# A change to a kernel

A Trainium2 kernel in raw Bass. Each change is traced through the code before it is run; then its result is given, and at the end why.

## The inputs

From the reference program:

~~~python
D_MODEL = 2048
BATCH = 1
SEQ = 256
DEPTH = 2
CHUNK = 64
Q_BLOCK = 128
NORM_EPS = 1e-6
A_HEADS = 8
A_HEAD_DIM = 128
IDX_HEADS = 16
IDX_DIM = 64
TOPK_MAX = 256
POOL_WINDOWS = (2, 4, 8, 16)
POOL_GROUP = 256
POOL_WIDTH = POOL_GROUP * len(POOL_WINDOWS)
C_HEADS = 8
Q_LORA = 512
KV_LORA = 256
QK_NOPE = 128
QK_ROPE = 64
V_HEAD = 128
ROPE_THETA = 10000.0
LRU_WIDTH = 1024
LRU_BLOCKS = 8
LRU_CONV = 4
LRU_C = 8.0
D_FF = 4096
FFN_CONV = 3
A_WIDTH = A_HEADS * A_HEAD_DIM
AB_IN = 3 * A_WIDTH + IDX_HEADS * IDX_DIM + IDX_DIM + IDX_HEADS + POOL_WIDTH
AB_OUT = A_WIDTH + POOL_WIDTH
CD_IN = Q_LORA + KV_LORA + QK_ROPE + 2 * LRU_WIDTH
CD_OUT = C_HEADS * V_HEAD + LRU_WIDTH
N_EVEN = (DEPTH + 1) // 2
N_ODD = DEPTH // 2
D_MIX = D_MODEL
N_GROUPS = 4
GROUP_W = D_MIX // N_GROUPS
HEAD_DIM = 128
N_HEADS = GROUP_W // HEAD_DIM
DIFF_QK_DIM = HEAD_DIM // 2
MOBA_BLOCK = 256
MOBA_TOPK = 3
MOBA_Q_CHUNK = 64
GLA_DK = HEAD_DIM // 2
GLA_DV = HEAD_DIM
GLA_RANK = 16
def setup_inputs(seed=0):
    out = dict(first_inputs(seed))
    for name, value in second_inputs(seed + 1).items():
        if name != "x":
            out[name + "_2"] = value
    return out
def setup_inputs(seed=0):
    import zlib
    import numpy as np
    out = dict(_drawn_inputs(seed))
    spreads = {}
    factors = {'q_norm_g': 4.454,
     'kv_norm_g': 3.309,
     'lru_ba': 5.176,
     'norm_g_2': 4.965,
     'fox_fb_2': 64.0,
     'diff_lam_2': 8.0,
     'diff_norm_g_2': 8.0,
     'gla_ba_2': 7.293,
     'gla_norm_g_2': 8.0,
     'final_norm_g_2': 7.681}
    for name, (base, spread) in spreads.items():
        noise = np.random.default_rng([zlib.crc32(name.encode()), seed]).standard_normal(out[name].shape)
        drawn = base * np.exp(spread * noise) if base else spread * noise
        out[name] = jnp.asarray(drawn.astype(out[name].dtype))
    for name, factor in factors.items():
        out[name] = (out[name] * factor).astype(out[name].dtype)
    return out
~~~

## The kernel

This version passes the check below. Parts that the changes do not touch are left out, as marked.

~~~python
import concourse.bass as bass
from concourse import mybir
from contextlib import ExitStack
import numpy as np
P = 128
T = 256
KT = 16
D_MODEL = KT * P
UB = 8
RAW = 4
SPLIT = 4
BANKS = 4
# ... lines 13 to 25 left out
    at, out = 0, {}
# ... lines 27 to 49 left out
        self.post_norm = post_norm
# ... lines 51 to 54 left out
        self.last_heads = last_heads
        self.hybrid = hybrid
        self.last_gate = last_gate
        self.finish = finish
def program(nc, xT, pos, w, vec, tab, out, n_units):
# ... lines 60 to 62 left out
    with ctx:
# ... lines 64 to 69 left out
        H = sb("H", [P, 2, KT, T], f32r)
        HHI, HLO = H[:, 0], H[:, 1]
        with nc.sbuf_tensor("MR", [P, KT, T], f32r) as MR:
            pass
        M = sb("M", [P, KT, T])
# ... lines 75 to 81 left out
        RS = sb("RS", [P, T])
        BANK = [ctx.enter_context(nc.psum_tensor(f"BANK{b}", [P, 512], f32)) for b in range(8)]
        sems = {}
        def sem(name):
            if name not in sems:
                sems[name] = ctx.enter_context(nc.semaphore(name))
            return sems[name]
        def vcol(name, c):
            return V[:, bass.ds(c + VO[name], 1)]
        def tcol(name, n, at=0):
            return TB[:, TO[name] + at:TO[name] + at + n]
        ident, ones = tcol("ident", P), tcol("ones", P)
        def step_no(counts, name, n=1):
            counts[name] = counts.get(name, 0) + n
            return counts[name]
# ... lines 97 to 107 left out
        RUN_LRU = Run(16, UB, "f", "LRU", "part")
# ... lines 109 to 194 left out
        def head_small(what, h, at, n=1):
# ... lines 196 to 202 left out
        def small(at, n=1):
# ... lines 204 to 211 left out
        def short_wait(eng, c, r, u0, m):
            if r.ends_unit(m):
                eng.wait_ge(sem("unit_used"), u0 + (r.last(m) + 1) * r.blocks // UB)
# ... lines 215 to 234 left out
        GATES = (("gla", 0, 4), ("fox", 0, 4), ("diff", 0, 4), ("moba", 0, 2), ("moba", 2, 4))
# ... lines 236 to 245 left out
        def lru_halves(k):
            return BIGR[:, CD_A + k, :], BIGR[:, CD_YG + k, :]
# ... lines 248 to 266 left out
        def tick(c):
            if c.get("side"):
                next(c["side"], None)
        def drain_side(c):
            for _ in c["side"]:
                pass
            c["side"] = None
# ... lines 274 to 300 left out
            for m in range(full * BANKS, r.n):
                step(m // BANKS, m % BANKS)
        first = sum(r.n for r in (RUN_INDEX, RUN_U, RUN_Q, POOL_RUN, RUN_K, RUN_V, RUN_POOLED, RUN_HEADS))
# ... lines 304 to 313 stand in the diff
            for _ in parts:
                pass
        def begin(c, units, outputs):
            at = c.get("unit", 0), c.get("output", 0)
            c["unit"], c["output"] = at[0] + units, at[1] + outputs
# ... lines 319 to 323 left out
        def _(sp):
            for u in range(RAW):
                sp.dma_start(RING[u][:, :], w[u]).then_inc(sem(f"loaded{u}"), 16)
            with sp.Fori(1, n_units // RAW) as i:
                for s in range(RAW):
                    sp.wait_ge(sem("lo_done"), i * RAW + s - (RAW - 1))
                    sp.dma_start(RING[s][:, :], w[i * RAW + s]).then_inc(sem(f"loaded{s}"), 16)
            for u in range(n_units // RAW * RAW, n_units):
                sp.wait_ge(sem("lo_done"), u - (RAW - 1))
                sp.dma_start(RING[u % RAW][:, :], w[u]).then_inc(sem(f"loaded{u % RAW}"), 16)
            sp.wait_ge(sem("lo_done"), n_units)
            for part, (k, n) in enumerate(FINAL):
                sp.wait_ge(sem("final"), part + 1)
                sp.dma_start(out[:, k:k + n, :], M[:, k:k + n, :]).then_inc(sem("stored"), 16)
            sp.wait_ge(sem("stored"), 16 * len(FINAL))
        @block.tensor
        def _(pe):
            c = {}
            mm = nc.tensor.matmul
            def product(bank, s, kk, hi, lo, start, stop):
                for n, (wt, x) in enumerate([(WHI, hi), (WHI, lo), (WLO, hi)]):
                    last = mm(bank[:, 0:T], wt[s][:, kk, :], x, start=start and n == 0, stop=stop and n == 2)
                return last
# ... lines 347 to 363 left out
            def occupy(bank, n):
                for _ in range(n):
                    mm(bank[:, 0:T], ident, tcol("ones", T), start=True, stop=True)
            def run_q(r):
                u0, o0 = begin(c, r.units, r.n)
                for quad in range(r.n // 4):
                    pe.wait_ge(sem("bank_free"), o0 + 4 * (quad - 1) if quad else o0 - 2)
                    for k in range(0, r.blocks, 2):
                        at = u0 + quad * r.blocks // 2 + k // 2
                        pe.wait_ge(sem("lo_done"), at + 1)
# ... lines 374 to 376 left out
                        last.then_inc(sem("unit_used"), 1)
                        tick(c)
            def lead(r, u0, o0):
                banks = lead_banks(o0)
                pe.wait_ge(sem("bank_free"), o0)
# ... lines 382 to 385 left out
                for h in range(UB):
                    pe.wait_ge(sem("lo_done"), u0 + h + 1)
                    order = [(kk, o) for kk in (0, 1) for o in range(BANKS)] if h < UB - 1 else \
# ... lines 389 to 400 left out
                    last.then_inc(sem("unit_used"), 1)
# ... lines 402 to 405 left out
                    square_sums((KT - 2, KT - 1))
                else:
                    pe.wait_ge(sem("ones"), 16)
# ... lines 409 to 414 stand in the diff
                for k in tiles:
                    pe.wait_ge(sem("sq_done"), 16 * c["event"] - 15 + k)
# ... lines 417 to 435 stand in the diff
            def columns():
                c["columns"] = False
                pe.wait_ge(sem("rs_done"), c["rs_done"])
                for t in (0, 1):
                    last = mm(BANK[7][:, T + t:T + t + 1], RS[0:1, t * P:(t + 1) * P], ones[0:1, 0:1], start=True, stop=True)
                last.then_inc(sem("rs_turned"), 1)
            def run(r, beside=None, l=0):
# ... lines 443 to 445 left out
                led = BANKS if c.get("lead") else 0
                upo = r.blocks // UB
                src = {"H": lambda k: (HHI[:, k, :], HLO[:, k, :]), "HEADS": lambda k: (HHI[:, k, :], HLO[:, k, :]),
                       "MIXED": mixed, "POOLED": pooled, "LRU": lru_halves,
                       "HID": lambda k: (BIGR[:, k, :], BIGR[:, FF_T + k, :])}[r.src]
                halves = {"H": lambda k: H[:, :, k, :], "MIXED": lambda k: mixed_halves(k),
                          "HID": lambda k: BIGR[:, :, :].rearrange("p (n k) t -> p n k t", n=2)[:, :, k, :]}
                if r.src == "HID":
                    hid = step_no(c, "hid", FF_T) - FF_T
# ... lines 455 to 460 stand in the diff
                            step_v(i, j)
                        return
# ... lines 463 to 469 stand in the diff
                        pe.wait_ge(sem("lo_done"), i * (BANKS * upo) + (at + 1))
                        for kk in range(UB):
                            k = h * UB + kk
                            if c.get("normed") is not None and isinstance(i, int) and i == 0 and j == 0:
                                pe.wait_ge(sem("normed_lo"), c["normed"] + k + 1)
                            if r.src == "HID" and isinstance(i, int) and i == 0 and j == 0:
                                pe.wait_ge(sem("hid_lo"), hid + k + 1)
                            if r.src == "MIXED" and isinstance(i, int) and i == 0 and j == 0 and k in MIXED_STARTS:
# ... lines 478 to 487 stand in the diff
                            if r.wide:
                                last = product_wide(BANK[(o0 + j) % BANKS], at % SPLIT, kk, halves[r.src](k), src(k)[0], *ends)
                            else:
                                last = product(BANK[(o0 + j) % BANKS], at % SPLIT, kk, *src(k), *ends)
                        last.then_inc(sem("unit_used"), 1)
# ... lines 493 to 501 left out
                def step_v(i, j):
                    o = i * BANKS + (o0 + j)
                    if not isinstance(i, int) or o >= BANKS:
                        pe.wait_ge(sem("bank_free"), o - (BANKS - 1))
                    for h in range(2 * upo):
                        at = u0 + (j - 1) * upo + h
                        pe.wait_ge(sem("lo_done"), i * (BANKS * upo) + (at + 1))
# ... lines 509 to 512 left out
                        last.then_inc(sem("unit_used"), 1)
# ... lines 514 to 517 left out
            def short(r, ready=None):
                u0, o0 = begin(c, r.n * r.blocks // UB, r.n)
                for m in range(1, r.n, 2) if r.form == "v" else range(r.n):
                    pe.wait_ge(sem("bank_free"), o0 + m - (BANKS - 1))
                    if r.form == "v":
                        b0 = (m - 1) * r.blocks
                        if b0 % UB == 0:
                            pe.wait_ge(sem("lo_done"), u0 + b0 // UB + 1)
# ... lines 526 to 528 left out
                    else:
                        for k in range(r.blocks):
                            b = m * r.blocks + k
                            if b % UB == 0:
                                pe.wait_ge(sem("lo_done"), u0 + b // UB + 1)
# ... lines 534 to 537 left out
                    if r.ends_unit(m):
                        last.then_inc(sem("unit_used"), 1)
# ... lines 540 to 548 left out
            def post_norm(name, l, pre, pl):
                sums_by_token()
                new_tiles()
                c["lead"], c["columns"] = True, pre == "norm2"
# ... lines 553 to 555 left out
                pe.wait_ge(sem("bank_free"), o0)
# ... lines 557 to 582 left out
            def mla_norm():
                for n in (4, 2):
                    for k in range(n):
                        pe.wait_ge(sem("squared"), step_no(c, "squared"))
                        mm(BANK[7][:, 0:T], ones, TM[:, k, :], start=k == 0, stop=k == n - 1).then_inc(sem("summed"), 1)
# ... lines 588 to 591 left out
                pe.wait_ge(sem("bank_free"), o0 + RUN_C.n)
                yield from rope(MLA_ROPE[:1])
                yield from rest(5)
                pe.wait_ge(sem("bank_free"), o0 + RUN_C.n + RUN_X.n + Q_RUN.n)
# ... lines 596 to 601 left out
            def queries():
                pe.wait_ge(sem("bank_free"), c["output"] - (BANKS - 1))
# ... lines 604 to 641 left out
                pe.wait_ge(sem("bank_free"), o0 + 5)
# ... lines 643 to 677 left out
                pe.wait_ge(sem("bank_free"), v0 + 8)
# ... lines 679 to 687 left out
            def heads(kind, l, p0, v0):
# ... lines 689 to 691 left out
                pe.wait_ge(sem("bank_free"), p0)
# ... lines 693 to 702 left out
                for k in range(a.n + 2):
# ... lines 704 to 706 left out
                            pe.wait_ge(sem("bank_free"), v0 + h)
# ... lines 708 to 715 left out
                    if k < a.n:
                        if h0 + k >= 1:
                            pe.wait_ge(sem("p_masked"), h0 + k)
                        for t in (0, 1):
                            for j in range(a.sets):
                                parts = a.operands(k, t, j)
# ... lines 722 to 742 left out
            def hybrid(l):
                o0 = c["output"]
                c["side"] = together(
                    later(10, gla_levels(l, o0)), later(40, log_gates(l)),
# ... lines 747 to 752 stand in the diff
                first_norm=first_norm, run=run, index=index, windows=nothing,
                pool=lambda: (pe.wait_ge(sem("pooled"), 1), short(POOL_RUN)), attend=attend,
# ... lines 755 to 761 stand in the diff
            A = nc.scalar.activation
            def high(at, i, per):
                if isinstance(i, int) and i * per + at >= n_units:
                    return
                act.wait_ge(sem(f"loaded{at % RAW}"), i * (per * 16 // RAW) + 16 * (at // RAW + 1))
                if least(i) * per + at >= SPLIT:
                    act.wait_ge(sem("unit_used"), i * per + (at - (SPLIT - 1)))
                A(WHI[at % SPLIT][:, :, :], RING[at % RAW][:, :].rearrange("p (k n) -> p k n", k=UB), ACT.Copy)\
# ... lines 770 to 776 stand in the diff
            def halve(k, name, l):
                A(HHI[:, k, :], X[:, k, :], ACT.Identity, scale=vcol(name, KT * l + k)).then_inc(sem("normed_hi"), 1)
            def first_norm():
                for quarter in range(4):
# ... lines 781 to 784 left out
                    if quarter == 1:
                        act.dma_start(TB[:, :TO["chunk"]], tab[:, :TO["chunk"]]).then_inc(sem("ones"), 16)
# ... lines 787 to 790 left out
            def scale():
                if c.get("scale"):
                    root(RS[:, :])
                    c["scale"] = None
# ... lines 795 to 801 stand in the diff
                        high(at, 0, 0)
                    for k in (2 * p, 2 * p + 1):
                        if u0:
                            act.wait_ge(sem("x_new"), x0 + k + 1)
                        elif k % 4 == 0:
# ... lines 807 to 815 left out
                    if p >= 2:
                        high(u0 + SPLIT + p - 2, 0, 0)
                        tick(c)
                for k in (KT - 2, KT - 1):
                    square(k, X[:, k, :], taken, e)
                high(u0 + SPLIT + 6, 0, 0)
                tick(c)
# ... lines 823 to 834 stand in the diff
                    p0 = c.get("pairs", 0)
                    c["pairs"] = p0 + r.n // 2
                led = BANKS if c.get("lead") else 0
# ... lines 838 to 843 stand in the diff
                    bank = BANK[(o0 + j) % BANKS]
                    taps_led = led and r.kind == "ffn" and isinstance(i, int) and (i, j) == (1, 0)
                    ends = r.tail and isinstance(i, int) and i * BANKS + j == r.n - 1
# ... lines 847 to 857 left out
                    if r.kind == "part" or r.kind == "v" and j % 2 or r.kind == "q" and j == 3:
                        act.wait_ge(sem("unit_used"), i * per + (u0 + (j + 1) * upo))
                    if r.kind == "part":
                        A(M[:, i * BANKS + j, :], bank[:, 0:T], ACT.Copy).then_inc(sem("bank_free"), 1)
# ... lines 862 to 865 left out
                                .then_inc(sem("bank_free"), 1)
                    elif r.kind == "q" and j == 3:
                        for t, b in enumerate(quad_banks(o0, i)):
                            A(tokens(r.dst, r.n)[:, t, i * 4 * P:(i + 1) * 4 * P], b[:, :], ACT.Identity,
                              scale=small(RS_COL + t))\
# ... lines 871 to 877 stand in the diff
                        if r.kind == "add" and r.last:
                            A(M[:, k, :], X[:, k, :], ACT.Identity, scale=vcol("final", k)).then_inc(sem("gained"), 1)
                        elif r.kind == "add":
                            halve(k, "norm2", 1)
                    if r.kind == "ffn":
# ... lines 883 to 909 left out
            def short(r, leave=None, early=False):
                u0, o0 = begin(c, r.n * r.blocks // UB, r.n)
                for m in range(r.n):
# ... lines 913 to 920 left out
                        leave(m, BANK[(o0 + m) % BANKS])
                    if m == r.last(m) and r.ends_unit(m):
                        high(u0 + SPLIT + ((m + 1) * r.blocks // UB - 1), 0, 0)
# ... lines 924 to 932 stand in the diff
            def scores(o0):
                act.wait_ge(sem("bank_free"), o0)
                act.dma_start(BIG[64:128, AB_KI + 1, :], BIG[0:64, AB_MISC, :]).then_inc(sem("keys_moved"), 16)
# ... lines 936 to 945 left out
            def pool():
                o0 = c["output"]
                def leave(m, bank):
                    act.wait_ge(sem("bank_free"), o0 + m + 1)
                    A(BIGR[:, AB_U + m, :], M[:, 8 + m, :], ACT.Copy).then_inc(sem("pool_hi"), 1)
                short(POOL_RUN, leave)
            def constants():
# ... lines 953 to 955 left out
                A(small(SM + 8, 8), small(SM, 8), ACT.Exp, scale=-1.0).then_inc(sem("lru_exp"), 1)
# ... lines 957 to 960 left out
            def mla_norm(o0):
                n0 = 0
                for n, width in ((4, 512), (2, 256)):
                    act.wait_ge(sem("bank_free"), o0 + n0 + n)
# ... lines 965 to 971 left out
                    for k in range(n):
                        act.wait_ge(sem("normed"), step_no(c, "normed"))
                        A(BIGR[:, CD_NHI + n0 + k, :], TM[:, 4 + k, :], ACT.Copy).then_inc(sem("normed_hi"), 1)
                        yield
                    n0 += n
            def conv():
                for n in range(8):
                    act.wait_ge(sem("conv_done"), n + 1)
                    A(BIGR[:, CD_XL + n, :], M[:, n, :], ACT.Copy).then_inc(sem("conv_hi"), 1)
                    if n % 2:
                        yield from rest(4)
            def queries():
                copy_to = lambda at: lambda m, bank: A(big(at + m), bank[:, 0:T], ACT.Copy).then_inc(sem("bank_free"), 1)
# ... lines 985 to 988 left out
                      .then_inc(sem("bank_free"), 1))
# ... lines 990 to 998 left out
            def states():
                act.wait_ge(sem("lru_scale"), 1)
                for f, to in ((ACT.Exp, lambda n: big(CD_A + n)), (ACT.Tanh, lambda n: M[:, 8 + n, :])):
                    for n in range(8):
                        A(to(n), big(CD_GR + n), f, scale=small(LRU_C + n)).then_inc(sem("lru_a"), 1)
# ... lines 1004 to 1006 left out
                for half in (0, 4):
                    act.wait_ge(sem("lru_m2"), half // 4 + 1)
                    m2 = BIG[:, CD_GR + half:CD_GR + half + 4, :]
                    A(m2, m2, ACT.Sqrt, scale=-1.0).then_inc(sem("lru_mult"), 1)
# ... lines 1011 to 1013 left out
                    act.wait_ge(sem("bank_free"), o0 + N)
# ... lines 1015 to 1022 left out
            def hi(n, N, done):
                act.wait_ge(sem("lru_out"), done)
                A(BIGR[:, CD_A + n:CD_A + N, :], BIG[:, CD_GR + n:CD_GR + N, :], ACT.Copy).then_inc(sem("lru_hi"), 1)
            def mixer_cd():
                o0 = c["output"]
                y0 = o0 + RUN_C.n + RUN_X.n + Q_RUN.n + KN_RUN.n + KV_RUN.n + LRU_RUN.n
                free = c["unit"] + sum(r.units for r in (RUN_C, RUN_X, RUN_Y)) + 12
# ... lines 1030 to 1036 stand in the diff
                    square(m, M[:, m, :], "sq_added", e)
                short(LAST_HEADS, leave, early=True)
            def log_gates(l):
                act.wait_ge(sem("forget_abs"), l + 1)
                A(TM[32:36, 1, :], TM[32:36, 1, :], ACT.Exp, scale=-1.0).then_inc(sem("forget_exp"), 1)
# ... lines 1042 to 1055 left out
            def gla_levels(l, o0):
                q = BIG[:, Z_GQ:Z_GQ + 2, :]
                act.wait_ge(sem("bank_free"), o0 + 5)
                A(q, q, ACT.Copy, scale=64 ** -0.5).then_inc(sem("gla_scaled"), 1)
                yield
                act.wait_ge(sem("decay_abs"), l + 1)
                A(TM[:, 6:8, :], TM[:, 6:8, :], ACT.Exp, scale=-1.0).then_inc(sem("decay_exp"), 1)
# ... lines 1063 to 1077 left out
            def heads(kind, l, free=0):
# ... lines 1079 to 1081 left out
                for k in range(a.n + (3 if a.split else 1)):
                    if a.split and k >= 3:
                        act.wait_ge(sem("p_head_taken"), h0 + k - 2)
                        if k == 3:
                            act.wait_ge(sem("unit_used"), free)
                        A(HHI[:, k - 3, :], a.out(k - 3), ACT.Copy).then_inc(sem("p_head_hi"), 1)
# ... lines 1088 to 1097 left out
                    if 1 <= k <= a.n:
# ... lines 1099 to 1102 left out
                        A(turned_flat(h), BANK[6][:, 0:3 * P], ACT.Copy).then_inc(sem("p_turned_out"), 1)
# ... lines 1104 to 1107 left out
            def swap(l, n, o0):
                kind, at = TURNS[n]
                act.wait_ge(sem("bank_free"), o0 + at + 4)
                if n or l:
                    act.wait_ge(sem("roped"), len(MLA_ROPE) + 16 * l + 4 * n)
                for src, dst, rows in TURN_ROWS[kind]:
                    act.dma_start(SWAPPED[dst:dst + rows], BIG[src:src + rows, at:at + 4, :]).then_inc(sem("swapped"), 16)
                yield
            def gate(n, l, g0):
                act.wait_ge(sem("bank_free"), g0 + 4 * GROUPS.index(GATES[n][0]) + GATES[n][2])
# ... lines 1118 to 1122 left out
                A(BIGR[:, gate_out(n), :], z, ACT.Copy).then_inc(sem("mixed_hi"), 1)
                yield
            def hybrid(l):
                o0 = c["output"]
                c["gates"] = o0 + 45
                c["side"] = together(
# ... lines 1129 to 1132 left out
                    *(later(at, gate(n, l, o0 + 45)) for n, at in enumerate(GATE_AT)))
            def last_gate(l):
                drain_side(c)
                whole(gate(len(GATES) - 1, l, c["gates"]))
            schedule(Engine(
# ... lines 1138 to 1144 stand in the diff
            v = nc.vector
            TT, TS, STT = v.tensor_tensor, v.tensor_scalar, v.scalar_tensor_tensor
            def then(ins):
                ins.then_inc(sem("dve_step"), 1)
                dve.wait_ge(sem("dve_step"), step_no(c, "dve_step"))
            def low(at, i, per):
# ... lines 1151 to 1153 left out
                TT(WLO[at % SPLIT][:, :, :], RING[at % RAW][:, :].rearrange("p (k n) -> p k n", k=UB),
                   WHI[at % SPLIT][:, :, :].bitcast(f32), ALU.subtract).then_inc(sem("lo_done"), 1)
# ... lines 1156 to 1163 left out
            def mean(width, to):
                dve.wait_ge(sem("summed"), c["summed"])
# ... lines 1166 to 1172 left out
            def scale():
                if c.get("scale"):
                    squares(1)
                    mean(D_MODEL, RS[:, :])
                    dve.wait_ge(sem("root"), step_no(c, "rstd"))
                    v.reciprocal(RS[:, :], TM[:, 11, :]).then_inc(sem("rs_done"), 1)
                    dve.wait_ge(sem("rs_done"), step_no(c, "rs_done"))
                    c["scale"] = None
# ... lines 1181 to 1184 left out
            def lead(r, u0, o0, leave):
                post, (pre, pl) = c["lead"]
                if post:
                    dve.wait_ge(sem("spread"), step_no(c, "spread"))
                for p in range(UB):
                    for at in FIRST_UNITS[p] if u0 == 0 else ():
                        low(at, 0, 0)
                    for k in (2 * p, 2 * p + 1):
                        if post:
# ... lines 1194 to 1198 left out
                            TT(X[:, k, :], X[:, k, :], TM[:, 8 + k % 2, :], ALU.add).then_inc(sem("x_new"), 1)
# ... lines 1200 to 1214 left out
                for j in range(BANKS):
                    if j < BANKS - 1:
                        dve.wait_ge(sem("lead_out"), step_no(c, "lead_out"))
                    else:
                        dve.wait_ge(sem("unit_used"), u0 + UB)
# ... lines 1220 to 1222 left out
            def run(r, beside=None, l=0):
# ... lines 1224 to 1233 left out
                def scaled(i, j, bank):
                    if r.kind == "f":
# ... lines 1236 to 1238 left out
                        TT(at, at if r.wide else bank[:, 0:T], RS[:, :], ALU.mult).then_inc(sem("bank_free"), 1)
# ... lines 1240 to 1243 left out
                    both(y, bank).then_inc(sem("bank_free"), 1)
# ... lines 1245 to 1250 left out
                def step(i, j):
# ... lines 1252 to 1266 left out
                    if r.kind in ("f", "add", "ffn", "m"):
                        dve.wait_ge(sem("unit_used"), i * per + (u0 + (j + 1) * upo))
                    if r.src == "HEADS":
                        m = M[:, i * BANKS + j, :]
                        TT(m, m, bank[:, 0:T], ALU.add).then_inc(sem("bank_free"), 1)
                    if r.src == "HID":
                        both(M[:, i * BANKS + j, :], bank).then_inc(sem("bank_free"), 1)
                    if r.kind == "add":
                        x = X[:, i * BANKS + j, :]
                        if r.wide:
                            TT(x, x, bank[:, 0:T], ALU.add).then_inc(sem("half_added"), 1)
                            dve.wait_ge(sem("half_added"), i * BANKS + (a0 + j + 1))
                            TT(x, x, bank[:, T:2 * T], ALU.add).then_inc(sem("bank_free"), 1)
                        else:
                            TT(x, x, bank[:, 0:T], ALU.add).then_inc(sem("bank_free"), 1)
# ... lines 1282 to 1295 left out
                led = BANKS if c.get("lead") else 0
# ... lines 1297 to 1310 left out
            def short(r, leave=None):
                u0, o0 = begin(c, r.n * r.blocks // UB, r.n)
                for m in range(r.n):
# ... lines 1314 to 1316 left out
                    elif not r.ends_unit(m):
                        step_no(c, "short_out")
                    if r is LAST_HEADS and m == r.n - 1:
                        c["owed"] = u0 + SPLIT + (r.n * r.blocks // UB - 1)
# ... lines 1321 to 1327 stand in the diff
                dve.wait_ge(sem("root"), step_no(c, "rstd"))
                then(v.reciprocal(small(RECIP_COL, 2), small(ROOT_COL, 2)))
# ... lines 1330 to 1335 stand in the diff
            def scores(o0):
                dve.wait_ge(sem("bank_free"), o0)
                k = BIG[:, AB_MISC, :]
# ... lines 1339 to 1380 left out
                        .then_inc(sem("bank_free"), 1)
                    dve.wait_ge(sem("bank_free"), o0 + m + 1)
# ... lines 1383 to 1452 left out
                    dve.wait_ge(sem("bank_free"), o0 + n + 2)
# ... lines 1454 to 1469 left out
            def lru():
                o0 = c["output"]
                def leave(m, bank):
                    if m >= 8:
                        dve.wait_ge(sem("bank_free"), o0 + m + 1)
                        TT(M[:, m - 8, :], M[:, m - 8, :], TM[:, m % 4, :], ALU.mult).then_inc(sem("lru_in"), 1)
# ... lines 1476 to 1507 left out
            def gated(n, N, done):
                dve.wait_ge(sem("lru_gelu"), done)
                h = BIG[:, CD_GR + n:CD_GR + N, :]
                TT(h, h, BIG[:, CD_YG + n:CD_YG + N, :], ALU.mult).then_inc(sem("lru_out"), 1)
            def low_half(n, N, done):
                dve.wait_ge(sem("lru_hi"), done)
                TT(BIGR[:, CD_YG + n:CD_YG + N, :], BIG[:, CD_GR + n:CD_GR + N, :],
                   BIGR[:, CD_A + n:CD_A + N, :].bitcast(f32), ALU.subtract).then_inc(sem("lru_lo"), N - n)
            def rope(tiles):
                for n, (k, rot, cos, sin) in enumerate(tiles):
                    g = step_no(c, "rope")
                    dve.wait_ge(sem("rope_done"), g)
                    TT(TM[:, 10 + n % 2, :], BANK[5][:, 0:T], sin, ALU.mult).then_inc(sem("rope_read"), 1)
# ... lines 1521 to 1550 left out
                TT(M[:, m, :], M[:, m, :], bank[:, 0:T], ALU.add).then_inc(sem("bank_free"), 1)
# ... lines 1552 to 1560 left out
                v.tensor_tensor_scan(e, TB[rows, TO["ones"]:TO["ones"] + T], x, 0.0, ALU.mult, ALU.add)\
# ... lines 1562 to 1602 left out
            def gla_levels(l):
# ... lines 1604 to 1614 left out
                    last = v.tensor_tensor_scan(CUM[:, i, :], tcol("ones", T), TM[:, 4 + i, :], 0.0, ALU.mult, ALU.add)
# ... lines 1616 to 1621 left out
                for n, B in enumerate(LEVELS):
                    if n:
                        dve.wait_ge(sem("level_ready"), n0 + n)
                    if B:
# ... lines 1626 to 1629 left out
                        TT(e[:, 1], ref, even, ALU.subtract).then_inc(sem("decays"), 1)
# ... lines 1631 to 1733 left out
            def gate(n, l):
                done = len(GATES) * l + n + 1
                z, x = BIG[:, gate_z(n), :], BIG[:, gate_out(n), :]
                dve.wait_ge(sem("silu"), done)
# ... lines 1738 to 1742 left out
                dve.wait_ge(sem("mixed_hi"), done)
# ... lines 1744 to 1746 left out
            def hybrid(l):
                c["side"] = together(
                    later(10, gla_levels(l)), later(36, log_gates(l)),
                    *(later(at, turn(l, n)) for n, at in enumerate((47, 56, 63, 71))),
                    later(62, heads("fox", l)), later(77, gla_heads(l)), later(80, heads("diff", l)),
                    later(104, heads("moba", l)), later(105, diff_norm(l)),
                    *(later(at + 1, gate(n, l)) for n, at in enumerate(GATE_AT)))
            def last_gate(l):
# ... lines 1755 to 1764 stand in the diff
                run=run, index=index, windows=lambda: None, pool=pool, attend=attend, attended=lambda: drain_side(c),
                post_norm=post_norm, mixer_cd=mixer_cd, queries=queries, lru=lru,
                first_heads=lambda: short(FIRST_HEADS, add_partial), last_heads=lambda: short(LAST_HEADS, add_partial),
                hybrid=hybrid, last_gate=last_gate, finish=finish))
        @block.gpsimd
        def _(pool):
# ... lines 1771 to 1775 left out
            def run(r, beside=None, l=0):
# ... lines 1777 to 1780 left out
                if r.kind == "ffn":
# ... lines 1782 to 1784 left out
                    def scaled(i, j):
                        y = TM[:, 8 + j, :]
                        pool.wait_ge(sem("bank_free"), i * BANKS + (o0 + j + 1))
                        g.tensor_tensor(y, y, RS[:, :], ALU.mult).then_inc(sem("y_scaled"), 1)
                    def gate(i, k):
                        done = i * 2 + (p0 + k + 1)
                        pool.wait_ge(sem("gelu_done"), done)
                        a = TM[:, 6 + k % 2, :]
                        g.tensor_tensor(a, TM[:, 4 + k % 2, :], TM[:, 2 * (k % 2) + 1, :], ALU.mult).then_inc(sem("gated"), 1)
                        pool.wait_ge(sem("gated"), done)
                        g.tensor_copy(BIGR[:, i * 2 + k, :], a).then_inc(sem("hid_hi"), 1)
                        pool.wait_ge(sem("hid_hi"), done)
# ... lines 1797 to 1804 left out
                    gate(0, 0)
                    groups(pool, c, r, step, led=BANKS)
                    gate(r.n // BANKS, -1)
# ... lines 1808 to 1819 stand in the diff
                pool.wait_ge(sem("bank_free"), RUN_INDEX.n + RUN_U.n)
                for gr in range(4):
                    u = BIG[:, AB_U + 2 * gr:AB_U + 2 * gr + 2, :]
                    src = u
                    for lev in range(gr + 1):
# ... lines 1825 to 1828 left out
                        src = dst
# ... lines 1830 to 1840 left out
            def hybrid(l):
# ... lines 1842 to 1850 left out
                g.tensor_copy(M[64:128, 12:16, :], k[64:128]).then_inc(sem("keys_halved"), 1)
            nothing = lambda *a, **k: None
            schedule(Engine(
                first_norm=sums, run=run, index=nothing, windows=windows, pool=nothing, attend=nothing, attended=nothing,
                post_norm=nothing, mixer_cd=nothing, queries=nothing, lru=nothing, first_heads=nothing,
                last_heads=sums, hybrid=hybrid, last_gate=nothing, finish=nothing))
def columns(a):
    return np.ascontiguousarray(a.reshape(-1, P).T)
def stream(a):
    K, N = a.shape
    b = a.reshape(K // P, P, N // P, P).transpose(2, 0, 1, 3).reshape(-1, UB, P, P)
    return b.transpose(0, 2, 1, 3).reshape(-1, P, UB * P)
# ... lines 1863 to 1870 left out
def stream_led(a):
    return np.concatenate([stream_quads(a[:, :4 * P]), stream(a[:, 4 * P:])])
def turn(half, dim):
    r = np.zeros((P, P), np.float32)
    for at in range(0, P, dim):
# ... lines 1876 to 1883 left out
    for at in range(0, P, dim):
# ... lines 1885 to 1911 left out
    def rows(a, at=0):
# ... lines 1913 to 1929 left out
def weights(i):
    parts = []
# ... lines 1932 to 1937 left out
    def ffn(l):
        up = i["ffn_up"][l].reshape(D_MODEL, 2, FF_T, P).transpose(0, 2, 1, 3).reshape(D_MODEL, 2 * FF_T * P)
        return [stream_led(up), stream(i["ffn_down"][l])]
    parts += [stream(i["ab_w_out"][0][1024:]), stream(i["ab_w_out"][0][:1024])] + ffn(0)
    cq, ckv, kr, x, y = np.split(i["cd_w_in"][0], np.cumsum([512, 256, 64, 1024]), 1)
    parts += [stream_led(np.concatenate([cq, ckv, kr, kr], 1)), stream(x)]
    up = i["w_q_up"][0].reshape(512, 8, 192)
    parts += [stream(np.concatenate([up[:, :, :P].reshape(512, 1024), up[:, :, P:].reshape(512, 512)], 1))]
    up = i["w_kv_up"][0].reshape(256, 8, 256)
# ... lines 1947 to 1953 stand in the diff
        first = np.concatenate([pad(np.concatenate([ga, ga, ff], 1), P), gq, gk, fq, fk, dq, dk, mq, mk], 1)
        parts += [stream(first) if l else stream_led(first)]
        parts += [stream_quads(np.concatenate([fv, gv, dv, mv], 1))]
        out = i["w_out_2"][l]
        parts += [stream(a) for a in (gg, fg, dg, mg, np.concatenate([out[1536:], out[:1536]]))]
# ... lines 1959 to 1974 left out
~~~

## The check

Each version is built for the chip and then run in the instruction-level simulator with its race detector on. The run must end, and the outputs must be finite and agree with the reference within bounds. A version can fail by a data race, a semaphore race, a deadlock, NaN or inf, wrong values, a read of memory that it has not written, or a refusal by the build. The simulator fills memory that was never written with NaN and refuses most reads of bytes that still belong to an earlier tile.

## Change 1, to the kernel above

~~~diff
--- before.py
+++ after.py
@@ -304,10 +304,15 @@
         second = sum(r.n for r in (*FFN[0], RUN_C, RUN_X, Q_RUN, KN_RUN, KV_RUN, LRU_RUN, RUN_Y, RUN_LRU, FIRST_HEADS, LAST_HEADS))
         UP_OUTPUTS = first, first + second
         SUMMED_ADDED = (0, 1, 3, 5, 7, 9, 10)
+        ADDED = (15, 15, 15, 13, 15, 15, 15)
+        def added_until(n):
+            return sum(ADDED[:n])
         FIRST_UNITS = ((0,), (1, 2), (3,)) + ((),) * 5
         FINAL = ((0, 4), (4, 4), (8, 4), (12, 2), (14, 2))
         def lead_banks(o0):
             return [BANK[4], BANK[5], BANK[6], BANK[(o0 + 3) % BANKS]]
+        def lru_banks(o0):
+            return [BANK[(o0 + o) % BANKS] for o in range(BANKS)]
         def quad_banks(o0, quad):
             return [BANK[(o0 + 2 * (quad % 2) + t) % BANKS] for t in (0, 1)]
         def whole(parts):
@@ -409,6 +414,22 @@
                     sums()
                 step_no(c, "rs_done")
                 c["normed"] = None
+            def lead_lru(u0, o0):
+                banks = lru_banks(o0)
+                pe.wait_ge(sem("bank_free"), o0)
+                for h in range(4):
+                    pe.wait_ge(sem("lo_done"), u0 + h + 1)
+                    order = [(kk, o) for kk in (0, 1) for o in range(BANKS)] if h < 3 else \
+                            [(kk, o) for o in range(BANKS) for kk in (0, 1)]
+                    for kk, o in order:
+                        k = 2 * h + kk
+                        if o == 0:
+                            pe.wait_ge(sem("lru_lo"), k + 1)
+                        last = product(banks[o], (u0 + h) % SPLIT, 4 * kk + o, *lru_halves(k), k == 0, k == UB - 1)
+                        if k == UB - 1 and o < BANKS - 1:
+                            last.then_inc(sem("lru_lead_out"), 1)
+                    last.then_inc(sem("unit_used"), 1)
+                    tick(c)
             def square_sums(tiles):
                 if tiles[0] == 0:
                     step_no(c, "event")
@@ -417,19 +438,23 @@
                     last = mm(BANK[7][:, 0:T], ones, TM[:, k % 4, :], start=k == 0, stop=k == KT - 1)
                     last.then_inc(sem("sq_read" if k < KT - 1 else "summed"), 1)
             def sums():
-                pe.wait_ge(sem("sq_added"), 15 * step_no(c, "added"))
+                pe.wait_ge(sem("sq_added"), added_until(step_no(c, "added")))
                 mm(BANK[7][:, 0:T], ones, TM[:, 4, :], start=True, stop=False)
                 pe.wait_ge(sem("sq_done"), 16 * step_no(c, "event"))
                 mm(BANK[7][:, 0:T], ones, TM[:, 3, :], start=False, stop=True).then_inc(sem("summed"), 1)
             def sums_by_token():
                 at = lambda t: BANK[7][:, T + t:T + t + 1]
                 tokens_of = lambda tile, t: TM[:, tile, t * P:(t + 1) * P]
-                pe.wait_ge(sem("sq_added"), 15 * step_no(c, "added"))
-                mm(at(0), tokens_of(4, 0), ones[:, 0:1], start=True, stop=False)
-                pe.wait_ge(sem("sq_done"), 16 * step_no(c, "event"))
-                mm(at(0), tokens_of(3, 0), ones[:, 0:1], start=False, stop=True)
-                mm(at(1), tokens_of(4, 1), ones[:, 0:1], start=True, stop=False)
-                mm(at(1), tokens_of(3, 1), ones[:, 0:1], start=False, stop=True).then_inc(sem("summed"), 1)
+                n = step_no(c, "added")
+                pe.wait_ge(sem("sq_added"), added_until(n))
+                done = 16 * step_no(c, "event")
+                for t in (0, 1):
+                    mm(at(t), tokens_of(4, t), ones[:, 0:1], start=t == 0, stop=False)
+                for k in range(ADDED[n - 1], 16):
+                    pe.wait_ge(sem("sq_done"), done - 15 + k)
+                    for t in (0, 1):
+                        last = mm(at(t), tokens_of(k % 4, t), ones[:, 0:1], start=False, stop=k == 15 and t == 1)
+                last.then_inc(sem("summed"), 1)
             def spread(bank):
                 pe.wait_ge(sem("diagonal"), step_no(c, "diagonal"))
                 mm(bank[:, 0:T], ones, TM[:, 11, :], start=True, stop=True).then_inc(sem("spread"), 1)
@@ -455,6 +480,9 @@
                 if led:
                     c["lead"] = False
                     lead(r, u0, o0)
+                if r is RUN_LRU:
+                    lead_lru(u0, o0)
+                    led = BANKS
                 def step(i, j):
                     if r.form == "v":
                         if j % 2:
@@ -463,7 +491,7 @@
                     o = i * BANKS + (o0 + j)
                     if r in (RUN_POOLED, RUN_GATES) and isinstance(i, int) and i == 0:
                         pe.wait_ge(sem("bank_free"), o0 - 4 if j < 2 else o0 + 1)
-                    elif not isinstance(i, int) or o >= BANKS and not (led and i == 1 and j < BANKS - 1):
+                    elif not isinstance(i, int) or o >= BANKS and not (led and r is not RUN_LRU and i == 1 and j < BANKS - 1):
                         pe.wait_ge(sem("bank_free"), o - (BANKS - 1))
                     for h in range(upo):
                         at = u0 + j * upo + h
@@ -478,10 +506,6 @@
                                 pe.wait_ge(sem("mixed_lo"), step_no(c, "mixed"))
                             if r.src == "POOLED" and isinstance(i, int) and i == 0 and j == 0:
                                 pe.wait_ge(sem("pool_lo"), k + 1)
-                            if r.src == "LRU" and isinstance(i, int) and i == 0 and j == 0:
-                                if k == 0:
-                                    occupy(BANK[o0 % BANKS], 7)
-                                pe.wait_ge(sem("lru_lo"), k + 1)
                             if r.src == "HEADS" and isinstance(i, int) and i == 0 and j == 0:
                                 pe.wait_ge(sem("p_head_lo"), k + 1)
                             ends = k == 0, k == r.blocks - 1
@@ -747,6 +771,9 @@
                     later(62, heads("fox", l, o0 + 13, o0 + 33)), later(76, gla_heads(l, o0 + 29)),
                     later(80, heads("diff", l, o0 + 21, o0 + 41)), later(104, heads("moba", l, o0 + 29, o0 + 45)),
                     later(105, head_norm(M[:, 4:8, :], (BANK[5], BANK[5]))))
+            def finish():
+                sums_by_token()
+                spread(BANK[c["output"] % BANKS])
             nothing = lambda *a, **k: None
             head_ready = lambda at: lambda k: pe.wait_ge(sem("p_head_lo"), HEADS_AB + at + k + 1)
             schedule(Engine(
@@ -755,7 +782,7 @@
                 attended=lambda: drain_side(c), post_norm=post_norm, mixer_cd=mixer_cd, queries=queries, lru=lru,
                 first_heads=lambda: short(FIRST_HEADS, head_ready(0)),
                 last_heads=lambda: short(LAST_HEADS, head_ready(4)),
-                hybrid=hybrid, last_gate=lambda l: drain_side(c), finish=sums))
+                hybrid=hybrid, last_gate=lambda l: drain_side(c), finish=finish))
         @block.scalar
         def _(act):
             c = {}
@@ -770,7 +797,7 @@
                     .then_inc(sem("hi_done"), 1)
             def square(k, x, taken, n):
                 if k >= 4:
-                    act.wait_ge(sem(taken), 15 * n + (k - 3))
+                    act.wait_ge(sem(taken), n + (k - 3))
                 A(TM[:, k % 4, :], x, ACT.Square).then_inc(sem("sq_done"), 1)
             def table_of_roots():
                 A(small(ROOT_1), ones[:, 0:1], ACT.Sqrt)
@@ -795,7 +822,7 @@
             def lead(r, u0):
                 name, l = c["lead"]
                 taken = "sq_read" if u0 else "sq_added"
-                e = step_no(c, "lead_event" if u0 else "added") - 1
+                e = 15 * (step_no(c, "lead_event") - 1) if u0 else added_until(step_no(c, "added") - 1)
                 x0 = step_no(c, "x_new", KT) - KT if u0 else 0
                 for p in range(UB):
                     for at in FIRST_UNITS[p] if u0 == 0 else ():
@@ -823,12 +850,24 @@
                 scale()
                 high(u0 + SPLIT + 7, 0, 0)
                 tick(c)
+            def lead_lru(u0, o0):
+                for h in range(3):
+                    high(u0 + SPLIT + h, 0, 0)
+                    tick(c)
+                for o, bank in enumerate(lru_banks(o0)):
+                    if o < BANKS - 1:
+                        act.wait_ge(sem("lru_lead_out"), o + 1)
+                    else:
+                        act.wait_ge(sem("unit_used"), u0 + 4)
+                    A(M[:, o, :], bank[:, 0:T], ACT.Copy).then_inc(sem("bank_free"), 1)
+                high(u0 + SPLIT + 3, 0, 0)
+                tick(c)
             def run(r, beside=None, l=0):
                 u0, o0 = begin(c, r.units, r.n)
                 upo = r.blocks // UB
                 per = BANKS * upo
                 if r.kind in ("m", "add"):
-                    e = step_no(c, "added") - 1
+                    e = added_until(step_no(c, "added") - 1)
                     if r.kind == "m" or r.last:
                         table_of_roots()
                 if r.kind == "ffn":
@@ -838,6 +877,9 @@
                 if led:
                     lead(r, u0)
                     c["lead"] = None
+                if r is RUN_LRU:
+                    led = BANKS
+                    lead_lru(u0, o0)
                 if r.kind == "q":
                     act.wait_ge(sem("rs_columns"), step_no(c, "rs_columns"))
                 def step(i, j):
@@ -871,7 +913,7 @@
                                 .then_inc(sem("bank_free"), 2)
                     elif r.kind in ("m", "add"):
                         if not isinstance(i, int) or i:
-                            act.wait_ge(sem("sq_added"), i * BANKS + (15 * e + j - 3))
+                            act.wait_ge(sem("sq_added"), i * BANKS + (e + j - 3))
                         act.wait_ge(sem("bank_free"), i * BANKS + (o0 + j + 1))
                         k = i * BANKS + j
                         A(TM[:, j, :], (M if r.kind == "m" else X)[:, k, :], ACT.Square).then_inc(sem("sq_done"), 1)
@@ -924,9 +966,11 @@
                         tick(c)
                     if early and m < r.n - 1:
                         leave(m, BANK[(o0 + m) % BANKS])
-            def post_norm(name, l, pre, pl):
+            def root_by_token():
                 act.wait_ge(sem("mean_sq"), step_no(c, "rstd"))
                 A(small(ROOT_COL, 2), small(MEAN_COL, 2), ACT.Sqrt).then_inc(sem("root"), 1)
+            def post_norm(name, l, pre, pl):
+                root_by_token()
                 c["lead"], c["scale"] = (pre, pl), True
             def index():
                 c["side"] = later(1, scores(c["output"]))
@@ -1030,7 +1074,7 @@
                 c["side"] = together(later(7, constants()), later(10, mla_norm(o0)), later(23, conv()), later(42, states()),
                                      later(51, lru_out(y0)), later(58, heads("mla", 0, free)))
             def last_heads():
-                e, o0 = step_no(c, "added") - 1, c["output"]
+                e, o0 = added_until(step_no(c, "added") - 1), c["output"]
                 table_of_roots()
                 def leave(m, bank):
                     act.wait_ge(sem("bank_free"), o0 + m + 1)
@@ -1138,7 +1182,7 @@
                 first_norm=first_norm, run=run, index=index,
                 windows=lambda: None, pool=pool, attend=attend, attended=lambda: drain_side(c), post_norm=post_norm,
                 mixer_cd=mixer_cd, queries=queries, lru=lru, first_heads=lambda: short(FIRST_HEADS),
-                last_heads=last_heads, hybrid=hybrid, last_gate=last_gate, finish=scale))
+                last_heads=last_heads, hybrid=hybrid, last_gate=last_gate, finish=root_by_token))
         @block.vector
         def _(dve):
             c = {}
@@ -1321,7 +1365,7 @@
                     elif m == r.last(m) and r.ends_unit(m):
                         low(u0 + SPLIT + ((m + 1) * r.blocks // UB - 1), 0, 0)
                         tick(c)
-            def post_norm(name, l, pre, pl):
+            def factors_by_token():
                 squares(1)
                 dve.wait_ge(sem("summed"), c["summed"])
                 TS(small(MEAN_COL, 2), BANK[7][:, T:T + 2], 1.0 / D_MODEL, EPS, ALU.mult, ALU.add).then_inc(sem("mean_sq"), 1)
@@ -1330,6 +1374,8 @@
                 TT(TM[:, 11, :].rearrange("p (a t) -> p a t", a=2), ident.rearrange("p (a t) -> p a t", a=1).broadcast_to([P, 2, P]),
                    small(RECIP_COL, 2).rearrange("p (a t) -> p a t", t=1).broadcast_to([P, 2, P]), ALU.mult)\
                     .then_inc(sem("diagonal"), 1)
+            def post_norm(name, l, pre, pl):
+                factors_by_token()
                 c["lead"], c["scale"], c["columns"] = ((name, l), (pre, pl)), True, pre == "norm2"
             def index():
                 c["side"] = scores(c["output"])
@@ -1755,10 +1801,12 @@
                 drain_side(c)
                 whole(gate(len(GATES) - 1, l))
             def finish():
-                scale()
+                factors_by_token()
                 dve.wait_ge(sem("gained"), KT)
+                dve.wait_ge(sem("spread"), step_no(c, "spread"))
+                rs = BANK[c["output"] % BANKS][:, 0:T].rearrange("p (a t) -> p a t", a=1)
                 for k, n in FINAL:
-                    TT(M[:, k:k + n, :], M[:, k:k + n, :], RS[:, :].rearrange("p (a t) -> p a t", a=1).broadcast_to([P, n, T]),
+                    TT(M[:, k:k + n, :], M[:, k:k + n, :], rs.broadcast_to([P, n, T]),
                        ALU.mult).then_inc(sem("final"), 1)
             schedule(Engine(
                 first_norm=first_norm,
@@ -1808,12 +1856,12 @@
             def sums():
                 n = step_no(c, "added") - 1
                 done = 16 * SUMMED_ADDED[n]
-                for k in range(15):
+                for k in range(ADDED[n]):
                     pool.wait_ge(sem("sq_done"), done + k + 1)
                     if k == 0:
                         g.tensor_copy(TM[:, 4, :], TM[:, 0, :]).then_inc(sem("sq_added"), 1)
                     else:
-                        pool.wait_ge(sem("sq_added"), 15 * n + k)
+                        pool.wait_ge(sem("sq_added"), added_until(n) + k)
                         g.tensor_tensor(TM[:, 4, :], TM[:, 4, :], TM[:, k % 4, :], ALU.add).then_inc(sem("sq_added"), 1)
             def windows():
                 pool.wait_ge(sem("tables"), 16)
@@ -1947,7 +1995,7 @@
     parts += [stream(up[:, :, :P].reshape(256, 1024)), stream_pairs(up[:, :, P:].reshape(256, 1024))]
     parts += [i[n][0].transpose(1, 0, 2).reshape(1, P, UB * P) for n in ("lru_wa", "lru_wx")] + [stream(y)]
     out = i["cd_w_out"][0]
-    parts += [stream(a) for a in (out[1024:], out[:512], out[512:1024])] + ffn(1)
+    parts += [stream_led(out[1024:]), stream(out[:512]), stream(out[512:1024])] + ffn(1)
     for l in (0, 1):
         (fq, fk, fv, ff, fg, dq, dk, dv, dg, mq, mk, mv, mg, gq, gk, gv, ga, gg) = np.split(
             i["w_in_2"][l], np.cumsum([512, 512, 512, 4] + [512] * 9 + [256, 256, 512, 16]), 1)
~~~

### Trace

1. The hunks in order:
   - Tables `ADDED` and `added_until`, and `lru_banks`.
   - PE `lead_lru`: banks 0-3, `lru_lo`, new `lru_lead_out`, `unit_used`.
   - PE `sums` and `sums_by_token`: `BANK[7]` columns T and T+1, TM tiles 1-4.
   - PE `run`: calls `lead_lru`, sets `led`, and loses `occupy` and the `lru_lo` wait.
   - PE `finish`: a by-token sum and a spread into `BANK[output % 4]`.
   - ACT `square`, `lead`, `run`, `last_heads`: the `sq_added` base.
   - ACT `lead_lru`, `root_by_token`, `finish`.
   - DVE `factors_by_token`, and `finish` reading PSUM.
   - Pool `sums`: trip count.
   - Host: `stream_led(out[1024:])`.

2. Which event gets 13? `SUMMED_ADDED = (0, 1, 3, 5, 7, 9, 10)` has seven entries: the first norm, four events that each have a lead event behind them (1, 3, 5, 7), and two more at the end. Index 3 is thus the third event before a post norm, which fits `LAST_HEADS`. The cumulative bases are 0, 15, 30, 45, 58, 73, 88, with total 103.

3. Pool at n=3: `done` = 80 and k runs 0..12. Trip 0 waits `sq_done` 81 and brings `sq_added` to 46. Trip 1 waits `added_until(3) + 1` = 46. Trip 12 waits 57 and leaves 58. ACT `last_heads` has e = 45, and `square` waits `n + (k - 3)`: k=4 waits 46 (tile 0 taken), k=13 waits 55 (tile 1 taken by pool k=9), k=15 waits 57 (tile 3 taken by k=11). The maximum wait of 57 is below 58, so nothing hangs here.

4. PE for that event: n = 4, wait 58, and `done` = 16·6 = 96. Trip k=13 waits 96-15+13 = 94, the 14th square after 80; k=14 waits 95; k=15 waits 96. The tiles are 1, 2, 3, which hold squares 13, 14, 15, and the pool sum holds 0..12. All 16 are counted once. In a 15-event, only k=15 is looped, with wait `done` and tile 3, as in the removed lines.

5. Could a later write hit tiles 1-3 while PE reads them? The next squares belong to the lead and wait `x_new`. DVE makes `x_new` after `spread`, which follows `diagonal`, `root`, `mean_sq` and `summed`. `summed` sits on the last of those matmuls, and matmuls complete in program order by the Trainium skill's TensorE page. Ordered.

6. Two accumulations now share bank 7: `start=t == 0` on the first pair, then `start=False`. The Trainium skill's PSUM page says a starting matmul clears the written bits of the whole bank over its quadrants, and a non-starting one overwrites where the bit is clear. at(0) clears and writes column T. at(1) finds column T+1 clear and overwrites it. Later matmuls add to both. A start on t=1 would have cleared T's bit; it is absent. The stop flag comes only on the last matmul, and by that page it has no observable effect. Sums are right.

7. `sums` stays for events with ADDED 15: hybrid 0 gives `added_until(6)` = 88. The ACT run wait at i=1, j=0 becomes 4+(e-3) = e+1, matching tile 0 taken. In `lead`, the u0 case keeps 15 per lead event, since `sq_read` is raised for k < 15. `step_no` is still called once on whichever branch runs.

8. `lead_lru` weights: RUN_LRU has n=16, blocks=8, so one unit per output and four units for the first four outputs. Index `4 * kk + o` in unit h covers k = 2h+kk, output o, two rows of four blocks. `stream_quads` is left out, but its name, its use for `lead`, and `run_q`'s two k per unit agree with that layout. The remaining 12 outputs are plain `stream`; unit totals stay 16.

9. PE trips: h=0 waits `lo_done` u0+1 and `lru_lo` 1, 2. h=3 runs o-major, waits `lru_lo` 7, 8, and raises `lru_lead_out` for o = 0, 1, 2, then `unit_used` u0+4 on o=3. ACT copies bank o on count o+1, and bank 3 on u0+4. While ACT reads one bank, PE writes others. The four starts fall in four separate banks, so no bits are lost.

10. Are the banks free, and is reuse guarded? The entry wait is `bank_free` o0, all earlier outputs. At group 1, `led and r is not RUN_LRU` keeps the wait: j=0 needs o0+4-3 = o0+1, exactly the ACT copy of bank 0. j=3 needs o0+4. Heads on the side use banks 4 to 7, outside 0-3. No conflict.

11. Could the side work hang? ACT's first `high(u0 + 4)` waits `unit_used` u0+1, which now needs two `lru_lo`. Before, ACT's first part step waited the same count, which needed all eight, so the LRU tail had to be emitted earlier on ACT; the DVE `low` behind it was likewise gated. The new demand is weaker. PE and ACT each tick four times: ACT tick h follows unit h, as before. The later `high` units u0+5..u0+7 wait u0+2..u0+4. DVE keeps its four `low` trips. The removed `occupy` only fed bank o0%4 with throwaway products, and the removed `lru_lo` wait reappears per k.

12. How do PE and ACT skip group 0? Their `groups` calls are left out; `led = BANKS` is set before them on both, as for the other leads. DVE has no bank work for kind "part", so needs no skip.

13. Finish: PE n=7 waits 103, then `sq_done`, then raises `summed`. DVE writes MEAN_COL and raises `mean_sq`; ACT's `root_by_token` raises `root`; DVE writes TM[11] and raises `diagonal`; PE `spread` follows. The chain has no cycle. The spread bank was last read by DVE before its `bank_free`; ACT waited that before squaring, and PE waited `sq_done`, so the write is ordered. `c["output"]` advances alike on PE and DVE through `begin`.

14. DVE then waits `spread` and `gained` 16, and multiplies M by the bank: one PSUM and one SBUF input, fp32, legal for VectorE. The broadcast step is on a middle dimension. The spread multiplies ones by a diagonal of reciprocal roots, giving the token's factor on every partition, with the same 1/D_MODEL and EPS scaling. RS is no longer read.

15. Weighing: no fault was found. The riskiest new access is PE's reuse of banks 0-3 after `lead_lru`, closed by the retained `bank_free` wait; next is the shared start in bank 7, closed by the written bits. The residue is unprinted `groups`, `stream_quads` and any leftover 15-based count. The forecast is a pass.

Verdict before the run: it passes the check (chance of passing: 83 in 100).

### Result

The version passed the check.

## Why change 1 passed

A near version failed with a data race:

~~~text
PsumBankConflict: PSUM bank conflict (core 0): PE WRITE(BANK0) and the earlier Activation READ(BANK0) both use PSUM bank 0, partitions 0-31, and nothing orders them: the earlier instruction is Activation instruction #802 and engine PE is only synchronized with Activation instructions through #800.
Prior Instruction I-17297 : ACT Activation wait:S[lru_lead_out]>=1 out=[dt.float32@M_set:[[4096, 128], [1, 256]]] in=[dt.float32@BANK0_set:[[512, 128], [1, 256]], 0, 1, 0] func=ActivationFunctionType.Copy  update:S[bank_free]++1
[cut]
~~~

From that version to this one:

~~~diff
--- before.py
+++ after.py
@@ -492,5 +492,5 @@
                     if r in (RUN_POOLED, RUN_GATES) and isinstance(i, int) and i == 0:
                         pe.wait_ge(sem("bank_free"), o0 - 4 if j < 2 else o0 + 1)
-                    elif not isinstance(i, int) or o >= BANKS and not (led and i == 1 and j < BANKS - 1):
+                    elif not isinstance(i, int) or o >= BANKS and not (led and r is not RUN_LRU and i == 1 and j < BANKS - 1):
                         pe.wait_ge(sem("bank_free"), o - (BANKS - 1))
                     for h in range(upo):
~~~

The riskiest point is PE's second group of RUN_LRU. `lead_banks` uses banks 4, 5, 6 and only `BANK[(o0 + 3) % BANKS]`, so for those leads group 1 may skip `bank_free` for j = 0 to 2. `lru_banks` instead takes `BANK[(o0 + o) % BANKS]`, the four banks that group 1 writes next. PE's `last.then_inc(sem("unit_used"), 1)` comes after the lead's own matmuls and says nothing of ACT's copies into `M`.

The changed condition `led and r is not RUN_LRU` keeps the wait on `o - (BANKS - 1)`: o0+1 for j = 0, after ACT's first lead copy, up to o0+4 for j = 3. Each wait covers the copy of exactly the bank to be overwritten.

The near version lacks those words. Its message names ACT instruction I-17297, the copy that waits `lru_lead_out` >= 1 and reads BANK0, against a later PE write of BANK0, with PE synchronized only through Activation #800 while the copy is #802. The PE write's own line is cut, but the code leaves only group 1, j = 0: the first lead copy reads BANK0, j = 0 writes that bank again, and the near version's next `bank_free` wait in this run is at j = 3.

The deciding rule, in the message and in the Trainium skill's PSUM page, is that two engines on one bank and quadrant need an order. The hardware does not arbitrate.

The trace in hindsight. Step 10 decided it: it found the retained wait, o0+1 for j = 0 and o0+4 for j = 3, and the near run shows what happens without it for j < 3. Recounted and right: the bases 0, 15, 30, 45, 58, 73, 88 and the total 103, the waits 94, 95, 96, and the high waits u0+1 to u0+4. Step 8 rested on the left-out body of `stream_quads`, step 12 on left-out `groups` calls, and step 11 on DVE's left-out `low` calls. The pass settles these for the simulator: layout, skipping of group 0 and the absence of a hang. The shared start in bank 7 (step 6) also gave right values there; on a chip it is not run.

To carry over. When a lead pass is added that puts its outputs in the same rotating PSUM banks as the next group, check that a wait exemption written for leads in other banks does not also cover it.
